# A change to a kernel

A Trainium2 kernel in Tile. Each change is traced through the code before it is run; then its result is given, and at the end why.

## The inputs

From the reference program:

~~~python
D_MODEL = 1024
BATCH = 1
SEQ = 4096
DEPTH = 1
DEC_BATCH = 8
DEC_SEQ = 16
PAST_LEN = 1024
CHUNK = 64
MIX_WIDTH = D_MODEL
POOL_WINDOWS = (2, 4, 8, 16)
POOL_GROUP_DIM = D_MODEL // 16
POOL_WIDTH = len(POOL_WINDOWS) * POOL_GROUP_DIM
POOL_HIST = max(POOL_WINDOWS) - 1
CONV_WIDTH = 3 * D_MODEL // 8
CONV_K = 3
CONV_HIST = CONV_K - 1
GMLP_WIDTH = 3 * D_MODEL // 8
GMLP_HEADS = 6
GMLP_HEAD_DIM = GMLP_WIDTH // GMLP_HEADS
GMLP_CHUNK = 128
SPLIT_SIZES = (POOL_WIDTH, POOL_WIDTH,
               CONV_WIDTH, CONV_WIDTH, CONV_WIDTH, CONV_WIDTH,
               GMLP_WIDTH, GMLP_WIDTH, GMLP_WIDTH)
PROJ_WIDTH = sum(SPLIT_SIZES)
EPS = 1e-6
kernel_name = "hybrid_pool_conv_gmlp_stream_step"
_drawn_inputs = setup_inputs
def setup_inputs(seed: int = 0) -> dict:
    key = jax.random.key(seed)
    ks = jax.random.split(key, 20)
    nrm = lambda k, s, sc: jax.random.normal(k, s, jnp.float32) * sc
    D = D_MODEL
    return {
        "x_prompt": nrm(ks[0], (BATCH, SEQ, D), 1.0),
        "x_sample": nrm(ks[1], (DEC_BATCH, DEC_SEQ, D), 1.0),
        "state_pool": nrm(ks[2], (DEPTH, DEC_BATCH, POOL_HIST, POOL_WIDTH), 1.0),
        "state_conv": nrm(ks[3], (DEPTH, DEC_BATCH, CONV_HIST, CONV_WIDTH), 1.0),
        "c_prompt": nrm(ks[4], (BATCH, D), 1.0),
        "c_sample": nrm(ks[5], (DEC_BATCH, D), 1.0),
        "norm_g": 1.0 + nrm(ks[6], (DEPTH, D), 0.05),
        "w_ada": nrm(ks[7], (DEPTH, D, 3 * D), 0.5 * D ** -0.5),
        "b_ada": nrm(ks[8], (DEPTH, 3 * D), 0.02),
        "w_in": nrm(ks[9], (DEPTH, D, PROJ_WIDTH), D ** -0.5),
        "w_pool": nrm(ks[10], (DEPTH, len(POOL_WINDOWS), POOL_GROUP_DIM, POOL_GROUP_DIM), POOL_GROUP_DIM ** -0.5),
        "pool_scale": 1.0 + nrm(ks[11], (DEPTH, POOL_WIDTH), 0.1),
        "w_conv": nrm(ks[12], (DEPTH, CONV_K, CONV_WIDTH), CONV_K ** -0.5),
        "v_norm_g": 1.0 + nrm(ks[13], (DEPTH, GMLP_WIDTH), 0.05),
        "v_norm_b": nrm(ks[14], (DEPTH, GMLP_WIDTH), 0.02),
        "w_s": nrm(ks[15], (DEPTH, GMLP_HEADS, GMLP_CHUNK, GMLP_CHUNK), GMLP_CHUNK ** -0.5),
        "b_s": 1.0 + nrm(ks[16], (DEPTH, GMLP_HEADS, GMLP_CHUNK), 0.1),
        "w_out": nrm(ks[17], (DEPTH, MIX_WIDTH, D), MIX_WIDTH ** -0.5),
        "final_norm_g": 1.0 + nrm(ks[18], (D,), 0.05),
    }
def setup_inputs(seed=0):
    import zlib
    import numpy as np
    out = dict(_drawn_inputs(seed))
    spreads = {}
    factors = {'state_pool': 3.742, 'pool_scale': 6.36, 'v_norm_b': 2.963, 'b_s': 4.077}
    for name, (base, spread) in spreads.items():
        noise = np.random.default_rng([zlib.crc32(name.encode()), seed]).standard_normal(out[name].shape)
        drawn = base * np.exp(spread * noise) if base else spread * noise
        out[name] = __import__('jax').numpy.asarray(drawn.astype(out[name].dtype))
    for name, factor in factors.items():
        out[name] = (out[name] * factor).astype(out[name].dtype)
    return out
~~~

## The kernel

This version passes the check below.

~~~python
from contextlib import ExitStack
import numpy as np
import concourse.bass as bass
import concourse.tile as tile
from concourse import mybir
from concourse._compat import with_exitstack
from concourse.masks import make_identity
F32 = mybir.dt.float32
F16 = mybir.dt.float16
BF16 = mybir.dt.bfloat16
I32 = mybir.dt.int32
AF = mybir.ActivationFunctionType
ALU = mybir.AluOpType
AX = mybir.AxisListType
P = 128
D = 1024
KT = D // P
SEQ = 4096
NB = 8
ND = 16
TB = 2
BT = TB * P
NPB = SEQ // BT
EPS = 1e-6
WINDOWS = (2, 4, 8, 16)
HIST = 15
MAGIC = 0x5F3759DF
PARTS = ((0, 0), (0, 1), (1, 0))
COLS = dict(p=0, zp=256, gb=512, gc=896, hx=1280, zc=1664, u=2048, v=2432, zg=2816)
class Blk:
    def __init__(self, i):
        self.i = i
        self.dec = i == NPB
        self.n = P if self.dec else BT
        self.tt = self.n // P
        self.last = i == NPB - 1
@with_exitstack
def trunk_kernel(ctx, tc, x, xs, xT, xsT, cT, wada, bada, badag, ng, win, winpT, wout, wpool, pscale, wconv,
                 lng, lnb, lngr, lnbr, wsT, wsS, bsr, bsS, fg, stp, stc, csel, cexp, ccnt, cinv,
                 y, ys, npp, ncp, nps, ncs, nvs):
    nc = tc.nc
    gsd = nc.dram_tensor("gate_s", (P, D), F32, kind="Internal").ap()
    pool = lambda name, bufs, **kw: ctx.enter_context(tc.tile_pool(name=name, bufs=bufs, **kw))
    wts = pool("wts", 1)
    con = pool("con", 1)
    hlp = pool("hlp", 2)
    yfp = pool("yfp", 1)
    xp = pool("xp", 4)
    tp = pool("tp", 2)
    sm = pool("sm", 3)
    psp = pool("psp", 8, space=bass.MemoryType.PSUM)
    def psum(name):
        return psp.tile([P, 512], F32, tag="ps", name=name)
    def pow2(m, inv, s):
        u = sm.tile([P, 4], I32, tag="p2u", name="p2u")[:, :m.shape[1]]
        nc.vector.tensor_scalar(u, m.bitcast(I32), 1, 0x3F800000, ALU.logical_shift_right, ALU.bitwise_and)
        nc.vector.tensor_scalar(s.bitcast(I32), u, -1, 204 * 2 ** 23, ALU.mult, ALU.add)
        nc.vector.tensor_scalar(inv.bitcast(I32), u, 50 * 2 ** 23, None, ALU.add)
    def rsqrt(v, n):
        def new(name):
            return temp(name, n) if n > 8 else sm.tile([P, n], F32, tag=name, name=name)
        t = new("rs_t").bitcast(I32)
        nc.vector.tensor_scalar(t, v.bitcast(I32), 1, None, ALU.logical_shift_right)
        r = new("rs_r")
        nc.vector.tensor_scalar(r.bitcast(I32), t, -1, MAGIC, ALU.mult, ALU.add)
        y = new("rs_y")
        nc.vector.tensor_scalar(y, v, -0.5, None, ALU.mult)
        for _ in range(3):
            q = new("rs_q")
            nc.vector.tensor_tensor(q, r, r, ALU.mult)
            nc.vector.tensor_tensor(q, q, y, ALU.mult)
            r2 = new("rs_r")
            nc.vector.scalar_tensor_tensor(r2, q, 1.5, r, ALU.add, ALU.mult)
            r = r2
        return r
    def allsum(m, n=1):
        mb = sm.tile([P, 4], BF16, tag="asum", name="asum")[:, :n]
        with nc.allow_low_precision(reason="half the exponent of the sum is all that is used"):
            nc.vector.tensor_reduce(mb, m.rearrange("p (n w) -> p n w", n=n), AX.X, ALU.add)
        ps = psum("ps_sum")[:, :n]
        nc.tensor.matmul(ps, ones, mb, start=True, stop=True)
        return ps
    def split(dst_hi, dst_lo, src, s, pool=False, alone=False):
        if alone:
            nc.scalar.activation(src, src, AF.Identity, scale=s)
            nc.scalar.copy(dst_hi, src)
            nc.gpsimd.tensor_tensor(dst_lo, src, dst_hi, ALU.subtract)
            return
        if pool:
            nc.gpsimd.tensor_scalar(dst_hi, src, s, 1.0, ALU.mult, ALU.mult)
        else:
            nc.scalar.activation(dst_hi, src, AF.Identity, scale=s)
        nc.vector.scalar_tensor_tensor(dst_lo, src, s, dst_hi, ALU.mult, ALU.subtract)
    def bound(out, src):
        junk = wide("junk").bitcast(BF16)[:, :src.shape[1] * src.shape[2]].rearrange("p (a b) -> p a b", a=src.shape[1])
        nc.scalar.activation(junk, src, AF.Square, accum_out=out)
    def absmax(out, src, axis=AX.X):
        nc.vector.tensor_reduce(out, src, axis, ALU.max, apply_absolute_value=True)
    def temp(name, n, dtype=F32):
        return tp.tile([P, BT], dtype, tag="tt", name=name, bufs=9)[:, :n]
    def wide(name):
        return tp.tile([P, 2 * BT], F32, tag="xk", name=name, bufs=3)
    def seg(ap, f=ND):
        return ap.rearrange("p (s f) -> p s f", f=f)
    ones = con.tile([P, P], BF16, name="ones")
    nc.vector.memset(ones, 1.0)
    ident = con.tile([P, P], F32, name="ident")
    make_identity(nc, ident)
    def load(ap, shape, name, queue=None):
        t = con.tile(shape, F32, name=name)
        (queue or nc.sync).dma_start(t, ap)
        return t
    c_sb = load(cT, [P, KT, 32], "c_sb", nc.scalar)
    sel = load(csel, [P, NB + 1], "sel", nc.scalar)
    ba = load(bada, [P, 24], "ba", nc.scalar)
    g_in = load(ng, [P, KT], "g_in", nc.scalar)
    def xrows(k, t):
        return xs if k.dec else x[(k.i * TB + t) * P:(k.i * TB + t + 1) * P, :]
    def load_stats(k):
        ss = sm.tile([P, k.tt], F32, tag="ss", name="ss")
        for t in range(k.tt):
            xt = xp.tile([P, D], F32, tag="x", name="xt")
            nc.sync.dma_start(xt, xrows(k, t))
            nc.scalar.activation(xt, xt, AF.Square, accum_out=ss[:, t:t + 1])
        v = sm.tile([P, k.tt], F32, tag="msq", name="msq")
        nc.vector.tensor_scalar(v, ss, 1.0 / D, EPS, ALU.mult, ALU.add)
        return rsqrt(v, k.tt)
    blocks = [Blk(i) for i in range(NPB + 1)]
    order = [(g, j) for j in range(2) for g in ("gc", "hx", "gb", "zc")] + [("v", 0)]
    order += [(g, 2) for g in ("gc", "hx", "gb", "zc")] + [(g, j) for g in ("p", "zp") for j in range(2)]
    order += [(g, j) for j in range(3) for g in ("u", "zg")]
    width = lambda f: 3 if f[0] == "v" else 1
    slot = {f: sum(map(width, order[:i])) for i, f in enumerate(order)}
    NW, AHEAD = 25, 8
    LA, SC = 5, 6
    HP = 1
    RA, FO = 2, 6
    ALT = 20
    wall = wts.tile([P, NW + 8, 2 * KT * P], F16, name="wall")
    def parts(at, n):
        return wall[:, at:at + n, :].rearrange("p n c -> p (n c)").rearrange("p (a k c) -> p a k c", a=2, k=KT)
    def raw(at, n=1):
        return wall[:, at:at + n, :].rearrange("p n c -> p (n c)").bitcast(F32).rearrange("p (k c) -> p k c", k=KT)
    def w_load(f):
        for i in range(width(f)):
            src = winpT[f[1]] if f[0] == "p" else win[COLS[f[0]] // P + f[1] + i]
            nc.sync.dma_start(raw(slot[f] + i + AHEAD), src)
    state = {"at": 0}
    nc.scalar.activation(c_sb, c_sb, AF.Silu)
    nc.vector.tensor_scalar(ba[:, 8:16], ba[:, 8:16], 1.0, None, ALU.add)
    def ada_load(ch):
        st = raw(NW + 4 * (ch % 2) if ch > 1 else 4 * ch, 4)
        cuts = (0, 4, 6, 8) if ch == 1 else (0, 4, 8)
        for a, z in zip(cuts, cuts[1:]):
            nc.sync.dma_start(st[:, a:z, :], wada[ch, :, a:z, :])
        return st
    def ada_chunk(st):
        ps = psum("ps_ada")
        for k in range(KT):
            j = 32 * (k % 4)
            nc.tensor.matmul(ps[j:j + 32, :], c_sb[:, k, :], st[:, k, :], start=k < 4, stop=k >= 4,
                             tile_position=(0, j))
        t = wide("t_ada")
        nc.scalar.copy(t, ps)
        return t
    Am = con.tile([P, KT, NB + 1], F32, name="Am")
    Bm = con.tile([P, KT, NB + 1], F32, name="Bm")
    ih = con.tile([P, 1], F32, name="ih")
    sh = con.tile([P, 1], F32, name="sh")
    def hprep(b, r):
        n = b.n
        ps = psum("ps_r")
        for t in range(b.tt):
            nc.tensor.transpose(ps[:, t * P:(t + 1) * P], r[:, t:t + 1].broadcast_to([P, P]), ident)
        h = hlp.tile([P, 2, KT, BT], F16, tag="hl", name="h")
        for k2 in range(KT // 2):
            xk = wide("xk")[:, :2 * n].rearrange("p (a b) -> p a b", a=2)
            nc.sync.dma_start(xk, xsT[:, 2 * k2:2 * k2 + 2, :] if b.dec else xT[b.i, :, 2 * k2:2 * k2 + 2, :])
            for e in range(2):
                k = 2 * k2 + e
                t = temp("ht", n)
                hi, lo = h[:, 0, k, :n], h[:, 1, k, :n]
                if not b.dec:
                    A, B = Am[:, k, NB:NB + 1], Bm[:, k, NB:NB + 1]
                    nc.vector.scalar_tensor_tensor(t, xk[:, e, :], A, ps[:, :n], ALU.mult, ALU.mult)
                    nc.scalar.activation(hi, t, AF.Identity, bias=B)
                    nc.vector.scalar_tensor_tensor(lo, t, B, hi, ALU.add, ALU.subtract)
                else:
                    sh3 = [P, NB, ND]
                    A = Am[:, k, 0:NB].unsqueeze(2).broadcast_to(sh3)
                    B = Bm[:, k, 0:NB].unsqueeze(2).broadcast_to(sh3)
                    nc.vector.tensor_tensor(seg(t), seg(xk[:, e, :]), A, ALU.mult)
                    nc.vector.tensor_tensor(t, t, ps[:, :n], ALU.mult)
                    nc.vector.tensor_tensor(seg(t), seg(t), B, ALU.add)
                    nc.scalar.copy(hi, t)
                    nc.vector.tensor_tensor(lo, t, hi, ALU.subtract)
        if b.dec:
            nc.gpsimd.tensor_copy(h[:, :, :, n:n + ND], state["tail"])
        return h
    def normalise0(x0):
        one = wide("one")[:, :P]
        nc.vector.memset(one, 1.0)
        ps = psum("ps_r")[:, :BT]
        for q in range(2):
            sq = xp.tile([P, 4, BT], F32, tag="x", name="sq")
            nc.scalar.activation(sq, x0[:, 4 * q:4 * q + 4, :], AF.Square)
            for k in range(4):
                nc.tensor.matmul(ps, one, sq[:, k, :], start=q == 0 and k == 0, stop=q == 1 and k == 3)
        v = temp("msq", BT)
        nc.vector.tensor_scalar(v, ps, 1.0 / D, EPS, ALU.mult, ALU.add)
        r = rsqrt(v, BT)
        nc.vector.tensor_tensor(x0, x0, r.unsqueeze(1).broadcast_to([P, KT, BT]), ALU.mult)
    def hprep0(x0):
        h = hlp.tile([P, 2, KT, BT], F16, tag="hl", name="h")
        with tc.high_priority():
            for k in range(KT):
                t, hi = temp("ht", BT), h[:, 0, k, :]
                A, B = Am[:, k, NB:NB + 1], Bm[:, k, NB:NB + 1]
                nc.scalar.activation(hi, x0[:, k, :], AF.Identity, scale=A, bias=B)
                nc.vector.tensor_scalar(t, x0[:, k, :], A, B, ALU.mult, ALU.add)
                (nc.gpsimd if k % 2 else nc.vector).tensor_tensor(h[:, 1, k, :], t, hi, ALU.subtract)
        return h
    w_hl, w_inv = {}, {}
    at_v = order.index(("v", 0))
    groups = [order[0:1], order[1:2]] + [order[i:i + 2] for i in range(2, at_v, 2)] + [order[at_v:at_v + 1]]
    groups += [order[i:i + 2] for i in range(at_v + 1, len(order), 2)]
    def fold(i, st):
        pss = []
        for hf in range(2):
            ps = psum("ps_fold").rearrange("p (k c) -> p k c", k=4)
            for k in range(4):
                nc.tensor.matmul(ps[:, k, :], st[:, 4 * hf + k, :], state["G"]["wpool"][:, i, :], start=True, stop=True)
            pss.append(ps)
        for hf in range(2):
            nc.scalar.copy(st[:, 4 * hf:4 * hf + 4, :], pss[hf])
    def unfold():
        m = sm.tile([P, 4], F32, tag="wm", name="wm")
        sts = []
        for i in range(2):
            st = xp.tile([P, KT, P], F32, tag="x", name="st_p")
            nc.sync.dma_start(st, win[COLS["p"] // P + i])
            bound(m[:, i:i + 1], st)
            sts.append(st)
        inv = con.tile([P, 2], F32, name="pinv")
        s = sm.tile([P, 2], F32, tag="ps", name="ps", bufs=1)
        pow2(allsum(m[:, 0:2], 2), inv, s)
        nc.vector.tensor_scalar(inv, inv, ih, None, ALU.mult)
        for i in range(2):
            w = parts(slot[("p", i)], 1)
            split(w[:, 0], w[:, 1], sts[i], s[:, i:i + 1])
            w_inv[("p", i)] = inv[:, i:i + 1]
    squares = con.tile([P, NW], F32, name="wsq")
    w_s = con.tile([P, len(order)], F32, name="w_s")
    w_i = con.tile([P, len(order)], F32, name="w_i")
    done = {"bound": 0, "scale": 0, "split": 0}
    def bound_next():
        i = done["bound"]
        f = order[i]
        for e in range(slot[f], slot[f] + width(f)):
            bound(squares[:, e:e + 1], raw(e + AHEAD))
        done["bound"] += 1
    def scale_next():
        i, n = done["scale"], len(groups[0])
        fs = groups.pop(0)
        a = slot[fs[0]]
        inv, s = w_i[:, i:i + n], w_s[:, i:i + n]
        pow2(allsum(squares[:, a:a + n * width(fs[0])], n), inv, s)
        nc.vector.tensor_scalar(inv, inv, ih, None, ALU.mult)
        done["scale"] += n
    def split_next():
        i = done["split"]
        f = order[i]
        w = parts(slot[f], width(f))
        for e in range(width(f)):
            cols = slice(e * P, (e + 1) * P)
            split(w[:, 0, :, cols], w[:, 1, :, cols], raw(slot[f] + e + AHEAD), w_s[:, i:i + 1],
                  pool=(slot[f] + e) % 4 < 3, alone=slot[f] >= ALT and slot[f] % 2 == 0)
        w_hl[f], w_inv[f] = w, w_i[:, i:i + 1]
        done["split"] += 1
    def prep_to(bounds, splits):
        while done["scale"] < min(splits, len(order)):
            scale_next()
        while done["split"] < min(splits, len(order)):
            split_next()
        while done["bound"] < min(bounds, len(order)):
            bound_next()
    def prep_after(b, f):
        if b.i:
            return
        i = order.index(f) + 1
        if i == FO:
            for e in range(2):
                fold(e, raw(slot[("p", e)] + AHEAD))
        splits = i + min(LA, RA + i)
        bounds = max(splits, splits + SC)
        at_p = order.index(("p", 0))
        if i < FO:
            bounds = min(bounds, at_p)
        if i <= FO:
            splits = min(splits, at_p)
        prep_to(bounds, splits)
    def small_weights():
        g = {}
        g["wpool"] = load(wpool, [P, 2, P], "wpool_sb")
        g["pscale"] = load(pscale, [P, 2], "pscale_sb")
        g["wconv"] = load(wconv, [P, 3, 3], "wconv_sb")
        g["stc"] = load(stc, [P, 3, NB, 2], "stc_sb")
        g["cinv"] = load(cinv, [P, 2], "cinv_sb")
        g["ccnt"] = load(ccnt, [P, 2, ND], "ccnt_sb")
        lg = load(lng, [P, 6], "lng_sb")
        lb = load(lnb, [P, 6], "lnb_sb")
        g["qh"] = con.tile([P, 3, 2], F32, name="qh")
        g["ph"] = con.tile([P, 2, HIST], F32, name="ph")
        nc.vector.memset(g["qh"], 0.0)
        nc.vector.memset(g["ph"], 0.0)
        g["lg"], g["lb"] = lg, lb
        return g
    def mixer(g, dec):
        st = xp.tile([P, 6, P], F32, tag="x", name="st_ws")
        nc.sync.dma_start(st, wsS if dec else wsT)
        if not dec:
            nc.vector.memset(st[64:128, :, 0:64], 0.0)
        m = sm.tile([P, 1], F32, tag="wsm", name="wsm", bufs=1)
        bound(m, st)
        inv = sm.tile([P, 1], F32, tag="wsi", name="wsi", bufs=1)
        s = sm.tile([P, 1], F32, tag="wss", name="wss", bufs=1)
        pow2(allsum(m), inv, s)
        w = con.tile([P, 2, 6, P], F16, tag="ws", name="ws")
        split(w[:, 0], w[:, 1], st, s)
        gc = con.tile([P, 6], F32, tag="wsg", name="wsg")
        nc.vector.tensor_scalar(gc, g["lg"], inv, 2.0 ** -10, ALU.mult, ALU.mult)
        bias = con.tile([P, 6, P], F32, tag="wsb", name="wsb")
        nc.sync.dma_start(bias, (bsS if dec else bsr).broadcast_to([P, 6, P]))
        return w, gc, bias, inv
    def mixer_bias(g):
        w, _, bias, inv = g["mixer"]
        lbs = sm.tile([P, 6], F32, tag="lbs", name="lbs", bufs=1)
        nc.vector.tensor_scalar(lbs, g["lb"], inv, None, ALU.mult)
        one = wide("one").bitcast(F16)[:, :P]
        nc.vector.memset(one, 1.0)
        for i in range(2):
            ps = psum("ps_rs")
            for a in range(2):
                nc.tensor.matmul(ps[:, 0:384], one, w[:, a, 3 * i:3 * i + 3, :], start=a == 0, stop=a == 1)
            for j in range(3):
                e = 3 * i + j
                nc.vector.scalar_tensor_tensor(bias[:, e, :], ps[:, j * P:(j + 1) * P], lbs[:, e:e + 1],
                                               bias[:, e, :], ALU.mult, ALU.add)
    def gates(hf, t, g):
        hs = slice(hf * 512, hf * 512 + 512)
        ex = wide("ex")[:, :2 * P].rearrange("p (a b) -> p a b", a=2)
        nc.sync.dma_start(ex, cexp)
        for i in range(2):
            gt = g["gp"][:, hs] if i == 0 else wide("gate_s")
            nc.sync.dma_start(gt, badag[:, hs].broadcast_to([P, 512]))
            ps = psum("ps_gate")
            nc.tensor.matmul(ps, ex[:, i, :], t, start=True, stop=True)
            nc.vector.tensor_tensor(gt, ps, gt, ALU.add)
            if i:
                nc.scalar.dma_start(gsd[:, hs], gt)
    def out_load(hf):
        m = sm.tile([P, 4], F32, tag="wom", name="wom", bufs=1)
        sts = []
        for q in range(4):
            st = xp.tile([P, 2, 512], F32, tag="x", name="st_wo")
            nc.sync.dma_start(st, wout[hf, :, 2 * q:2 * q + 2, :])
            bound(m[:, q:q + 1], st)
            sts.append(st)
        return m, sts
    def out_weights(hf, g, m, sts):
        w = parts(NW + 4 * hf, 4)
        inv = con.tile([P, 1], F32, name=f"woinv{hf}")
        s = sm.tile([P, 1], F32, tag="ws", name="ws")
        pow2(allsum(m), inv, s)
        for q in range(4):
            split(w[:, 0, 2 * q:2 * q + 2, :], w[:, 1, 2 * q:2 * q + 2, :], sts[q], s)
        g["w"].append(w)
        g["inv"].append(inv)
    def proj(b, f, h, n=None):
        n = n or b.n
        w = w_hl[f]
        ps = psum(f"z_{f[0]}")[:, :n]
        terms = [(a, c, k) for k in range(KT) for a, c in PARTS]
        if b.i == 0 and order.index(f) < 2:
            terms = [(a, c, k) for a, c in PARTS for k in range(KT)]
        for i, (a, c, k) in enumerate(terms):
            nc.tensor.matmul(ps, w[:, a, k, :], h[:, c, k, :n], start=i == 0, stop=i == 3 * KT - 1)
        prep_after(b, f)
        return ps
    def finish(b, k, a, s, ya, ym):
        (nc.gpsimd if b.i == 0 and k < 5 else nc.vector).tensor_tensor(ya[:, k, :b.n], a, s, ALU.mult)
        y_bound(k, ya[:, k, :b.n], ym, s)
    def y_bound(k, yk, ym, junk):
        nc.scalar.activation(junk, yk, AF.Square, accum_out=ym[:, k:k + 1])
    def conv_gate(b, j, h):
        ps = proj(b, ("gc", j), h)
        gc = temp("gc", b.n)
        nc.scalar.activation(gc, ps, AF.Identity, scale=w_inv[("gc", j)])
        return gc
    def conv_tile(b, j, h, ya, ym, gc=None):
        G = state["G"]
        n = b.n
        wc = G["wconv"]
        gc = gc or conv_gate(b, j, h)
        ps = proj(b, ("hx", j), h)
        ci = w_inv[("hx", j)]
        q = tp.tile([P, BT + 2], F32, tag="q", name="q", bufs=2)
        c = temp("c", n)
        if not b.dec:
            q, cv, gv, pv = q[:, :n + 2], c, gc, ps
            at = lambda i: q[:, i:i + n]
            hist = q[:, 0:2]
            nc.gpsimd.tensor_copy(hist, G["qh"][:, j, :])
        else:
            q = q[:, :NB * (ND + 2)].rearrange("p (s f) -> p s f", f=ND + 2)
            cv, gv, pv = seg(c), seg(gc), seg(ps)
            at = lambda i: q[:, :, i:i + ND]
            nc.gpsimd.tensor_copy(q[:, :, 0:2], G["stc"][:, j])
        nc.vector.scalar_tensor_tensor(at(2), pv, ci, gv, ALU.mult, ALU.mult)
        if b.dec:
            nc.scalar.dma_start(ncs[:, j], q[:, :, ND:])
        else:
            nc.gpsimd.tensor_copy(G["qh"][:, j, :], q[:, n:n + 2])
        nc.scalar.activation(cv, at(2), AF.Identity, scale=wc[:, j, 2:3])
        for i in (1, 0):
            nc.vector.scalar_tensor_tensor(cv, at(i), wc[:, j, i:i + 1], cv, ALU.mult, ALU.add)
        ps = proj(b, ("gb", j), h)
        nc.vector.scalar_tensor_tensor(c, ps, w_inv[("gb", j)], c, ALU.mult, ALU.mult)
        ps = proj(b, ("zc", j), h)
        s = temp("sz", n)
        nc.scalar.activation(s, ps, AF.Silu, scale=w_inv[("zc", j)])
        finish(b, 2 + j, c, s, ya, ym)
    def pool_in(b, i, h):
        G = state["G"]
        n = b.n
        ps = proj(b, ("p", i), h, n + ND if b.dec else n)
        wi = w_inv[("p", i)]
        d = temp("d", n)
        def ext(name):
            t = tp.tile([P, BT + 16], F32, tag="pw", name=name, bufs=5)
            return t[:, :n + 16] if not b.dec else t[:, :NB * 32].rearrange("p (s f) -> p s f", f=32)
        pe = ext("pe")
        cut = (lambda t, a, z=None: t[:, a:z]) if not b.dec else (lambda t, a, z=None: t[:, :, a:z])
        if not b.dec:
            nc.gpsimd.tensor_copy(pe[:, 1:16], G["ph"][:, i, :])
            nc.scalar.activation(pe[:, 16:], ps, AF.Identity, scale=wi)
            nc.gpsimd.tensor_copy(G["ph"][:, i, :], pe[:, n + 1:])
            dv = d
        else:
            nc.sync.dma_start(pe[:, :, 1:16], stp[:, i])
            nc.scalar.activation(pe[:, :, 16:], seg(ps[:, :n]), AF.Identity, scale=wi)
            nc.scalar.activation(G["ph"][:, i, :], ps[:, n + 1:], AF.Identity, scale=wi)
            nc.scalar.dma_start(nps[:, i], pe[:, :, 17:])
            dv = seg(d)
        depth = (2, 4)[i]
        sums, lo = [pe], 1
        for e in range(depth):
            w = 1 << e
            lo += w
            s = ext("pw")
            nc.gpsimd.tensor_tensor(cut(s, lo), cut(sums[-1], lo), cut(sums[-1], lo - w, -w), ALU.add)
            sums.append(s)
        for e, rows in ((depth - 1, slice(0, 64)), (depth, slice(64, 128))):
            s = sums[e]
            nc.vector.scalar_tensor_tensor(dv[rows], cut(s, 16)[rows], G["cinv"][rows, i:i + 1],
                                           cut(pe, 16)[rows], ALU.mult, ALU.subtract)
            if b.i == 0:
                f = sm.tile([P, ND], F32, tag="cf", name="cf", bufs=1)
                nc.vector.tensor_tensor(f[rows], s[rows, 16:32], G["ccnt"][rows, i, :], ALU.mult)
                nc.vector.tensor_tensor(d[rows, 0:ND], f[rows], pe[rows, 16:32], ALU.subtract)
        return d
    def pool_out(b, i, d, h, ya, ym):
        G = state["G"]
        n = b.n
        if b.dec:
            ps = psum("ps_pl")[:, :n]
            nc.tensor.matmul(ps, G["wpool"][:, i, :], d, start=True, stop=True)
            d = ps
        ps = proj(b, ("zp", i), h)
        s = temp("sz", n)
        nc.scalar.activation(s, ps, AF.Silu, scale=w_inv[("zp", i)])
        nc.vector.scalar_tensor_tensor(ya[:, i, :n], d, G["pscale"][:, i:i + 1], s, ALU.mult, ALU.mult)
        y_bound(i, ya[:, i, :n], ym, s)
    def gmlp_v(b, h):
        f = ("v", 0)
        w, c = w_hl[f], w_inv[f]
        if b.i == 0:
            state["cv2"] = con.tile([P, 1], F32, name="cv2")
            nc.vector.tensor_tensor(state["cv2"], c, c, ALU.mult)
        vh = tp.tile([P, 2, 6, b.tt, 64], F16, tag="vh", name="vh", bufs=1)
        st = sm.tile([P, TB, 6], F32, tag="bst", name="bst", bufs=1)
        mv = sm.tile([P, TB, 2], F32, tag="bmv", name="bmv", bufs=1)
        pss = []
        for t in range(b.tt):
            ps = psum("z_v")[:, :384]
            i = 0
            for k in range(KT):
                for a, e in PARTS:
                    nc.tensor.matmul(ps, h[:, a, k, t * P:(t + 1) * P], w[:, e, k, :], start=i == 0, stop=i == 3 * KT - 1)
                    i += 1
            nc.vector.bn_stats(st[:, t, :], ps)
            nc.vector.bn_aggr(mv[:, t, :], st[:, t, :])
            pss.append(ps)
        prep_after(b, f)
        if True:
            tt = b.tt
            var = sm.tile([P, tt], F32, tag="var", name="var", bufs=1)
            nc.vector.tensor_scalar(var, mv[:, :tt, 1], state["cv2"], EPS, ALU.mult, ALU.add)
            r = rsqrt(var, tt)
            a = sm.tile([P, tt], F32, tag="va", name="va", bufs=1)
            nb = sm.tile([P, tt], F32, tag="vb", name="vb", bufs=1)
            nc.vector.tensor_scalar(a, r, c, 2.0 ** 10, ALU.mult, ALU.mult)
            nc.vector.scalar_tensor_tensor(nb, mv[:, :tt, 0], -1.0, a, ALU.mult, ALU.mult)
            for t in range(tt):
                v = tp.tile([P, 384], F32, tag="v32", name="v32", bufs=2)
                nc.vector.tensor_scalar(v, pss[t], a[:, t:t + 1], nb[:, t:t + 1], ALU.mult, ALU.add)
                v3 = seg(v, 64)
                nc.scalar.copy(vh[:, 0, :, t, :], v3)
                nc.vector.tensor_tensor(vh[:, 1, :, t, :], v3, vh[:, 0, :, t, :], ALU.subtract)
                if b.dec:
                    gb = xp.tile([P, 2, 384], F32, tag="x", name="gb_ln")
                    nc.sync.dma_start(gb[:, 0, :], lngr.broadcast_to([P, 384]))
                    nc.sync.dma_start(gb[:, 1, :], lnbr.broadcast_to([P, 384]))
                    vn = tp.tile([P, 384], F32, tag="v32", name="vn", bufs=2)
                    nc.vector.scalar_tensor_tensor(vn, v, 2.0 ** -10, gb[:, 0, :], ALU.mult, ALU.mult)
                    nc.vector.tensor_tensor(vn, vn, gb[:, 1, :], ALU.add)
                    nc.scalar.dma_start(nvs, vn)
        return vh
    def gmlp_mix(b, i, vh):
        G = state["G"]
        ps = psum("ps_mix")
        m = temp("mix", b.n)
        w, gc, bias, _ = G["mixer"]
        for e in range(2):
            hd = 2 * i + e
            o = ps[:, e * P:(e + 1) * P]
            for n, (a, c) in enumerate(PARTS):
                st = vh[:, a, hd, :, :] if not b.dec else vh[:, a, 2 * i:2 * i + 2, 0, :]
                nc.tensor.matmul(o, st, w[:, c, hd, :], start=n == 0, stop=n == 2)
            to = slice(64 * e, 64 * e + 64)
            for t in range(b.tt):
                of = to if b.dec else slice(64 * t, 64 * t + 64)
                nc.vector.scalar_tensor_tensor(m[to, t * P:(t + 1) * P], o[of], gc[of, hd:hd + 1],
                                               bias[of, hd, :], ALU.mult, ALU.add)
        return m
    def gmlp_out(b, i, m, h, ya, ym):
        n = b.n
        ps = proj(b, ("u", i), h)
        nc.vector.scalar_tensor_tensor(m, ps, w_inv[("u", i)], m, ALU.mult, ALU.mult)
        ps = proj(b, ("zg", i), h)
        s = temp("sz", n)
        nc.scalar.activation(s, ps, AF.Silu, scale=w_inv[("zg", i)])
        finish(b, 5 + i, m, s, ya, ym)
    def in_block(b, h):
        ym = sm.tile([P, KT], F32, tag="ym", name="ym")
        if b.i == 0:
            state["O"] = O = {"w": [], "inv": [], "gp": con.tile([P, D], F32, name="gate_p")}
            O["fg"] = con.tile([P, D], F32, name="fgain")
        gc = conv_gate(b, 0, h)
        if b.i == 1:
            state["pending"]()
        ya = yfp.tile([P, KT, BT], F32, tag="y", name="ya")
        conv_tile(b, 0, h, ya, ym, gc)
        if b.i == 1:
            t = ada_chunk(state["gate"][0])
            wo = out_load(0)
        conv_tile(b, 1, h, ya, ym)
        if b.i == 1:
            gates(0, t, state["O"])
            out_weights(0, state["O"], *wo)
        vh = gmlp_v(b, h)
        if b.i == 0:
            state["G"]["mixer"] = mixer(state["G"], False)
        if b.dec:
            state["G"]["mixer"] = mixer(state["G"], True)
        if b.i == 1:
            t = ada_chunk(state["gate"][1])
            wo = out_load(1)
        if b.dec:
            ds = [pool_in(b, i, h) for i in range(2)]
        conv_tile(b, 2, h, ya, ym)
        if b.i == 1:
            gates(1, t, state["O"])
            out_weights(1, state["O"], *wo)
        if not b.dec:
            ds = [pool_in(b, i, h) for i in range(2)]
        for i in range(2):
            pool_out(b, i, ds[i], h, ya, ym)
        if b.i == 0 or b.dec:
            mixer_bias(state["G"])
        if b.i == 0:
            nc.sync.dma_start(O["fg"], fg.broadcast_to([P, D]))
        for i in range(3):
            if b.i == 0 and i == HP:
                state["h"] = hprep(blocks[1], load_stats(blocks[1]))
            m = gmlp_mix(b, i, vh)
            gmlp_out(b, i, m, h, ya, ym)
        if b.last:
            nc.scalar.dma_start(ncp, state["G"]["qh"])
            state["tail"] = con.tile([P, 2, KT, ND], F16, name="tail")
            nc.gpsimd.tensor_copy(state["tail"], h[:, :, :, BT - ND:])
            unfold()
        if b.dec:
            nc.scalar.dma_start(npp, state["G"]["ph"])
        return ya, ym
    def scale_y(ym):
        iy = sm.tile([P, 1], F32, tag="iy", name="iy")
        sy = sm.tile([P, 1], F32, tag="sy", name="sy")
        pow2(allsum(ym), iy, sy)
        return iy, sy
    def split_y(b, ya, sy):
        yh = hlp.tile([P, 2, KT, BT], F16, tag="hl", name="yh")
        for k in range(KT):
            split(yh[:, 0, k, :b.n], yh[:, 1, k, :b.n], ya[:, k, :b.n], sy)
        return yh
    def out_block(b, yh, iy, mid=None):
        O = state["O"]
        io = sm.tile([P, 2], F32, tag="io", name="io")
        for hf in range(2):
            nc.vector.tensor_tensor(io[:, hf:hf + 1], iy, O["inv"][hf], ALU.mult)
        gate = O["gp"]
        if b.dec:
            gate = xp.tile([P, D], F32, tag="x", name="gate_s")
            nc.sync.dma_start(gate, gsd)
        cuts = (0, 512, 768, D) if b.dec else (0, 512, D)
        for t in range(b.tt):
            xt = xp.tile([P, D], F32, tag="x", name="xr")
            nc.sync.dma_start(xt, xrows(b, t))
            for c0, c1 in zip(cuts, cuts[1:]):
                hf, at = c0 // 512, slice(c0 % 512, c0 % 512 + c1 - c0)
                ps = psum("ps_o")[:, :c1 - c0]
                w = O["w"][hf]
                i = 0
                for k in range(KT):
                    for a, c in PARTS:
                        nc.tensor.matmul(ps, yh[:, a, k, t * P:(t + 1) * P], w[:, c, k, at], start=i == 0, stop=i == 3 * KT - 1)
                        i += 1
                if mid and t == 1 and c0 == 0:
                    mid()
                hs = slice(c0, c1)
                nc.vector.scalar_tensor_tensor(ps, ps, io[:, hf:hf + 1], gate[:, hs], ALU.mult, ALU.mult)
                nc.vector.tensor_tensor(xt[:, hs], ps, xt[:, hs], ALU.add)
            if b.dec:
                continue
            ss = sm.tile([P, 1], F32, tag="oss", name="oss")
            junk = wide("junk")
            nc.scalar.activation(junk.bitcast(BF16), xt, AF.Square, accum_out=ss)
            v = sm.tile([P, 1], F32, tag="omsq", name="omsq")
            nc.vector.tensor_scalar(v, ss, 1.0 / D, EPS, ALU.mult, ALU.add)
            r = rsqrt(v, 1)
            nc.vector.scalar_tensor_tensor(xt, xt, r, O["fg"], ALU.mult, ALU.mult)
            nc.scalar.dma_start(y[(b.i * TB + t) * P:(b.i * TB + t + 1) * P, :], xt)
        if not b.dec:
            return
        ss = sm.tile([P, 3], F32, tag="oss3", name="oss3", bufs=1)
        for i, (c0, c1) in enumerate(zip(cuts, cuts[1:])):
            junk = wide("junk").bitcast(BF16)
            nc.scalar.activation(junk[:, c0:c1], xt[:, c0:c1], AF.Square, accum_out=ss[:, i:i + 1])
            nc.gpsimd.tensor_tensor(xt[:, c0:c1], xt[:, c0:c1], O["fg"][:, c0:c1], ALU.mult)
        v = sm.tile([P, 1], F32, tag="omsq", name="omsq")
        nc.vector.tensor_reduce(v, ss, AX.X, ALU.add)
        nc.vector.tensor_scalar(v, v, 1.0 / D, EPS, ALU.mult, ALU.add)
        r = rsqrt(v, 1)
        nc.vector.tensor_scalar(xt[:, :512], xt[:, :512], r, None, ALU.mult)
        nc.sync.dma_start(ys[:, :512], xt[:, :512])
        nc.scalar.activation(xt[:, 512:], xt[:, 512:], AF.Identity, scale=r)
        nc.scalar.dma_start(ys[:, 512:], xt[:, 512:])
    def modulate():
        chunks = (2, 3, 0, 1)
        loaded = [ada_load(2)]
        x0 = yfp.tile([P, KT, BT], F32, tag="y", name="x0")
        nc.sync.dma_start(x0, xT[0])
        loaded += [ada_load(ch) for ch in chunks[1:]]
        normalise0(x0)
        bd = sm.tile([P, 4], F32, tag="bd", name="bd", bufs=1)
        t = ada_chunk(loaded[0])
        for n, ch in enumerate(chunks):
            t_next = ada_chunk(loaded[n + 1]) if n < 3 else None
            ps = psum("ps_mod")
            pv = ps[:, 0:64].rearrange("p (a b) -> p a b", a=4)[:, :, 0:NB + 1]
            for i in range(4):
                nc.tensor.matmul(pv[:, i, :], t[:, i * P:(i + 1) * P], sel, start=True, stop=True)
            t = t_next
            half = slice(ch % 2 * 4, ch % 2 * 4 + 4)
            bias = ba[:, ch * 4:ch * 4 + 4].unsqueeze(2).broadcast_to([P, 4, NB + 1])
            M = Am if ch >= 2 else Bm
            dst = M[:, half, :]
            nc.vector.tensor_tensor(dst, pv, bias, ALU.add)
            if ch >= 2:
                gv = g_in[:, half].unsqueeze(2).broadcast_to([P, 4, NB + 1])
                nc.vector.tensor_tensor(dst, dst, gv, ALU.mult)
            absmax(bd[:, n:n + 1], dst, AX.XY)
        for n, f in enumerate(order):
            w_load(f)
            if n == 3:
                state["G"] = small_weights()
        nc.vector.scalar_tensor_tensor(bd, bd, 2048.0, bd, ALU.mult, ALU.mult)
        pow2(allsum(bd), ih, sh)
        nc.vector.tensor_scalar(Am, Am, sh, None, ALU.mult)
        nc.vector.tensor_scalar(Bm, Bm, sh, None, ALU.mult)
        return x0
    prev = None
    with tc.manual_schedule(engines={mybir.EngineType.SP}):
        x0 = modulate()
        with tc.high_priority():
            prep_to(2, 0)
            prep_to(4, 2)
        h = hprep0(x0)
        ya, ym = in_block(blocks[0], h)
        state["gate"] = [ada_load(4), ada_load(5)]
    for b in blocks:
        if b.i > 0:
            ya, ym = in_block(b, h)
        if b.i == 0:
            h = state["h"]
        elif not b.dec:
            nb = blocks[b.i + 1]
            h = hprep(nb, load_stats(nb))
        got = {}
        def mid(b=b, ya=ya, ym=ym, got=got):
            got["iy"], got["sy"] = scale_y(ym)
            if b.dec:
                got["yh"] = split_y(b, ya, got["sy"])
            elif b.i == 0:
                state["y0"] = split_y(b, ya, got["sy"]), got["iy"]
        if b.i == 0:
            state["pending"] = mid
            continue
        if b.i == 1:
            prev = (blocks[0], *state["y0"])
        out_block(*prev, mid)
        prev = (b, got["yh"] if b.dec else split_y(b, ya, got["sy"]), got["iy"])
    out_block(*prev)
def kernel(x_prompt, x_sample, state_pool, state_conv, c_prompt, c_sample, norm_g, w_ada, b_ada,
           w_in, w_pool, pool_scale, w_conv, v_norm_g, v_norm_b, w_s, b_s, w_out, final_norm_g):
    import concourse.bacc as _bacc
    import concourse.tile as _tile
    from concourse import mybir as _mybir
    from concourse.bass_utils import run_bass_kernel_spmd as _run
    f = np.asarray
    cont = np.ascontiguousarray
    xp, xs = f(x_prompt)[0], f(x_sample).reshape(NB * ND, D)
    cc = np.concatenate([f(c_sample), f(c_prompt), np.zeros((32 - NB - 1, D), np.float32)], axis=0)
    col = lambda a, n: cont(f(a).reshape(n, P).T)
    ws = f(w_s)[0]
    wsS = np.zeros((P, 6, P), np.float32)
    for s in range(NB):
        sl = slice(s * ND, s * ND + ND)
        wsS[sl, :, sl] = ws[:, :ND, :ND].transpose(2, 0, 1)
    wp = f(w_pool)[0]
    wpb = np.zeros((P, 2, P), np.float32)
    for gi in range(4):
        sl = slice((gi % 2) * 64, (gi % 2) * 64 + 64)
        wpb[sl, gi // 2, sl] = wp[gi]
    bs = f(b_s)[0]
    twice = lambda a: cont(np.concatenate([f(a).reshape(6, 64).T] * 2, axis=0))
    csel = np.zeros((P, NB + 1), np.float32)
    cexp = np.zeros((P, 2, P), np.float32)
    for j in range(4):
        csel[32 * j + np.arange(NB + 1), np.arange(NB + 1)] = 1.0
        cexp[32 * j + NB, 0, :] = 1.0
        cexp[32 * j + np.arange(P) // ND, 1, np.arange(P)] = 1.0
    win_of = np.array([[WINDOWS[2 * i + p // 64] for i in range(2)] for p in range(P)])
    cinv = (1.0 / win_of).astype(np.float32)
    ccnt = (1.0 / np.minimum(np.arange(ND)[None, None, :] + 1, win_of[:, :, None])).astype(np.float32)
    ins = dict(
        x=xp, xs=xs,
        xT=cont(xp.reshape(NPB, BT, KT, P).transpose(0, 3, 2, 1)),
        xsT=cont(xs.reshape(P, KT, P).transpose(2, 1, 0)),
        cT=cont(cc.reshape(32, KT, P).transpose(2, 1, 0)),
        wada=cont(f(w_ada)[0].reshape(KT, P, 6, 512).transpose(2, 1, 0, 3)),
        bada=col(b_ada, 24),
        badag=f(b_ada)[:, 2 * D:],
        ng=col(norm_g, KT),
        win=cont(f(w_in)[0].reshape(KT, P, 25, P).transpose(2, 1, 0, 3)),
        winpT=cont(f(w_in)[0][:, :2 * P].reshape(KT, P, 2, P).transpose(2, 3, 0, 1)),
        wout=cont(f(w_out)[0].reshape(KT, P, 2, 512).transpose(2, 1, 0, 3)),
        wpool=wpb,
        pscale=col(pool_scale, 2),
        wconv=cont(f(w_conv)[0].reshape(3, 3, P).transpose(2, 1, 0)),
        lng=twice(v_norm_g),
        lnb=twice(v_norm_b),
        lngr=f(v_norm_g),
        lnbr=f(v_norm_b),
        wsT=cont(ws.transpose(2, 0, 1)),
        wsS=wsS,
        bsr=bs.reshape(1, 6, P),
        bsS=np.tile(bs[:, :ND], (1, NB)).reshape(1, 6, P),
        fg=f(final_norm_g).reshape(1, D),
        stp=cont(f(state_pool)[0].reshape(NB, HIST, 2, P).transpose(3, 2, 0, 1)),
        stc=cont(f(state_conv)[0].reshape(NB, 2, 3, P).transpose(3, 2, 0, 1)),
        csel=csel, cexp=cexp, ccnt=ccnt, cinv=cinv,
    )
    outs = dict(y=(SEQ, D), ys=(P, D), npp=(P, 2, HIST), ncp=(P, 3, 2), nps=(P, 2, NB, HIST),
                ncs=(P, 3, NB, 2), nvs=(P, 384))
    nc = _bacc.Bacc("TRN2", target_bir_lowering=False, num_devices=1, dynamic_dma_scratch_size=1024)
    arrays, args = {}, []
    for name, a in ins.items():
        a = cont(a)
        arrays[f"in_{name}"] = a
        args.append(nc.dram_tensor(f"in_{name}", a.shape, _mybir.dt.from_np(a.dtype), kind="ExternalInput").ap())
    for name, shape in outs.items():
        args.append(nc.dram_tensor(f"out_{name}", shape, F32, kind="ExternalOutput").ap())
    with _tile.TileContext(nc, schedule_with_timeline_sim=True) as tc:
        trunk_kernel(tc, *args)
    r = _run(nc, [arrays], core_ids=[0])
    got = {name: r.results[0][f"out_{name}"] for name in outs}
    y_prompt = got["y"][None]
    y_sample = got["ys"].reshape(NB, ND, D)
    npool_p = got["npp"].transpose(2, 1, 0).reshape(1, 1, HIST, 256)
    nconv_p = got["ncp"].transpose(2, 1, 0).reshape(1, 1, 2, 384)
    npool_s = got["nps"].transpose(2, 3, 1, 0).reshape(1, NB, HIST, 256)
    nconv_s = got["ncs"].transpose(2, 3, 1, 0).reshape(1, NB, 2, 384)
    nv_s = got["nvs"].reshape(1, NB, ND, 384)
    return tuple(cont(a) for a in (y_prompt, y_sample, npool_p, nconv_p, npool_s, nconv_s, nv_s))
~~~

## The check

Each version is built for the chip and then run in the instruction-level simulator with its race detector on. The run must end, and the outputs must be finite and agree with the reference within bounds. A version can fail by a data race, a semaphore race, a deadlock, NaN or inf, wrong values, a read of memory that it has not written, or a refusal by the build. The simulator fills memory that was never written with NaN and refuses most reads of bytes that still belong to an earlier tile. Tile gives a tile its slot at its first write; tiles of one tag take their slots in the order in which the code first writes them, while other ready work may be reordered; a deadlock over slots is found when the kernel is built. The race detector takes semaphore waits and drains, with what follows from them, as order. Queue order serves between TensorE's matmuls and transposes, except in the row-tile case below; on another engine it does not order a compute instruction's write after an earlier compute instruction's read, whatever the distance. It also counts as data races, when nothing orders them, two engines on one PSUM bank and 32-partition quadrant, reads included; two matmuls from different row tiles of one tiling mode into one bank and quadrant; and two Pool instructions in which different Q7 cores both read or both write the same 16 partitions, the cores being counted from each operand's start partition. A wait on an engine's compute instruction covers its earlier compute instructions. Most reads of SBUF or PSUM bytes last written under another tensor's name are refused, padding included.

## Change 1, to the kernel above

~~~diff
--- before.py
+++ after.py
@@ -67,8 +67,11 @@
         nc.vector.tensor_scalar(y, v, -0.5, None, ALU.mult)
         for _ in range(3):
             q = new("rs_q")
-            nc.vector.tensor_tensor(q, r, r, ALU.mult)
-            nc.vector.tensor_tensor(q, q, y, ALU.mult)
+            if n == 1:
+                nc.vector.scalar_tensor_tensor(q, r, r, y, ALU.mult, ALU.mult)
+            else:
+                nc.vector.tensor_tensor(q, r, r, ALU.mult)
+                nc.vector.tensor_tensor(q, q, y, ALU.mult)
             r2 = new("rs_r")
             nc.vector.scalar_tensor_tensor(r2, q, 1.5, r, ALU.add, ALU.mult)
             r = r2
@@ -132,9 +135,9 @@
     width = lambda f: 3 if f[0] == "v" else 1
     slot = {f: sum(map(width, order[:i])) for i, f in enumerate(order)}
     NW, AHEAD = 25, 8
-    LA, SC = 5, 6
+    LA, SC = 4, 6
     HP = 1
-    RA, FO = 2, 6
+    RA, FO = 3, 6
     ALT = 20
     wall = wts.tile([P, NW + 8, 2 * KT * P], F16, name="wall")
     def parts(at, n):
@@ -212,13 +215,12 @@
         nc.vector.tensor_tensor(x0, x0, r.unsqueeze(1).broadcast_to([P, KT, BT]), ALU.mult)
     def hprep0(x0):
         h = hlp.tile([P, 2, KT, BT], F16, tag="hl", name="h")
-        with tc.high_priority():
-            for k in range(KT):
-                t, hi = temp("ht", BT), h[:, 0, k, :]
-                A, B = Am[:, k, NB:NB + 1], Bm[:, k, NB:NB + 1]
-                nc.scalar.activation(hi, x0[:, k, :], AF.Identity, scale=A, bias=B)
-                nc.vector.tensor_scalar(t, x0[:, k, :], A, B, ALU.mult, ALU.add)
-                (nc.gpsimd if k % 2 else nc.vector).tensor_tensor(h[:, 1, k, :], t, hi, ALU.subtract)
+        for k in range(KT):
+            t, hi = temp("ht", BT), h[:, 0, k, :]
+            A, B = Am[:, k, NB:NB + 1], Bm[:, k, NB:NB + 1]
+            nc.scalar.activation(hi, x0[:, k, :], AF.Identity, scale=A, bias=B)
+            nc.vector.tensor_scalar(t, x0[:, k, :], A, B, ALU.mult, ALU.add)
+            (nc.gpsimd if k % 2 else nc.vector).tensor_tensor(h[:, 1, k, :], t, hi, ALU.subtract)
         return h
     w_hl, w_inv = {}, {}
     at_v = order.index(("v", 0))
@@ -426,10 +428,14 @@
             nc.vector.scalar_tensor_tensor(cv, at(i), wc[:, j, i:i + 1], cv, ALU.mult, ALU.add)
         ps = proj(b, ("gb", j), h)
         nc.vector.scalar_tensor_tensor(c, ps, w_inv[("gb", j)], c, ALU.mult, ALU.mult)
+        if ya is None:
+            state["pending"]()
+            ya = yfp.tile([P, KT, BT], F32, tag="y", name="ya")
         ps = proj(b, ("zc", j), h)
         s = temp("sz", n)
         nc.scalar.activation(s, ps, AF.Silu, scale=w_inv[("zc", j)])
         finish(b, 2 + j, c, s, ya, ym)
+        return ya
     def pool_in(b, i, h):
         G = state["G"]
         n = b.n
@@ -502,29 +508,28 @@
             nc.vector.bn_aggr(mv[:, t, :], st[:, t, :])
             pss.append(ps)
         prep_after(b, f)
-        if True:
-            tt = b.tt
-            var = sm.tile([P, tt], F32, tag="var", name="var", bufs=1)
-            nc.vector.tensor_scalar(var, mv[:, :tt, 1], state["cv2"], EPS, ALU.mult, ALU.add)
-            r = rsqrt(var, tt)
-            a = sm.tile([P, tt], F32, tag="va", name="va", bufs=1)
-            nb = sm.tile([P, tt], F32, tag="vb", name="vb", bufs=1)
-            nc.vector.tensor_scalar(a, r, c, 2.0 ** 10, ALU.mult, ALU.mult)
-            nc.vector.scalar_tensor_tensor(nb, mv[:, :tt, 0], -1.0, a, ALU.mult, ALU.mult)
-            for t in range(tt):
-                v = tp.tile([P, 384], F32, tag="v32", name="v32", bufs=2)
-                nc.vector.tensor_scalar(v, pss[t], a[:, t:t + 1], nb[:, t:t + 1], ALU.mult, ALU.add)
-                v3 = seg(v, 64)
-                nc.scalar.copy(vh[:, 0, :, t, :], v3)
-                nc.vector.tensor_tensor(vh[:, 1, :, t, :], v3, vh[:, 0, :, t, :], ALU.subtract)
-                if b.dec:
-                    gb = xp.tile([P, 2, 384], F32, tag="x", name="gb_ln")
-                    nc.sync.dma_start(gb[:, 0, :], lngr.broadcast_to([P, 384]))
-                    nc.sync.dma_start(gb[:, 1, :], lnbr.broadcast_to([P, 384]))
-                    vn = tp.tile([P, 384], F32, tag="v32", name="vn", bufs=2)
-                    nc.vector.scalar_tensor_tensor(vn, v, 2.0 ** -10, gb[:, 0, :], ALU.mult, ALU.mult)
-                    nc.vector.tensor_tensor(vn, vn, gb[:, 1, :], ALU.add)
-                    nc.scalar.dma_start(nvs, vn)
+        tt = b.tt
+        var = sm.tile([P, tt], F32, tag="var", name="var", bufs=1)
+        nc.vector.tensor_scalar(var, mv[:, :tt, 1], state["cv2"], EPS, ALU.mult, ALU.add)
+        r = rsqrt(var, tt)
+        a = sm.tile([P, tt], F32, tag="va", name="va", bufs=1)
+        nb = sm.tile([P, tt], F32, tag="vb", name="vb", bufs=1)
+        nc.vector.tensor_scalar(a, r, c, 2.0 ** 10, ALU.mult, ALU.mult)
+        nc.vector.scalar_tensor_tensor(nb, mv[:, :tt, 0], -1.0, a, ALU.mult, ALU.mult)
+        for t in range(tt):
+            v = tp.tile([P, 384], F32, tag="v32", name="v32", bufs=2)
+            nc.vector.tensor_scalar(v, pss[t], a[:, t:t + 1], nb[:, t:t + 1], ALU.mult, ALU.add)
+            v3 = seg(v, 64)
+            nc.scalar.copy(vh[:, 0, :, t, :], v3)
+            nc.vector.tensor_tensor(vh[:, 1, :, t, :], v3, vh[:, 0, :, t, :], ALU.subtract)
+            if b.dec:
+                gb = xp.tile([P, 2, 384], F32, tag="x", name="gb_ln")
+                nc.sync.dma_start(gb[:, 0, :], lngr.broadcast_to([P, 384]))
+                nc.sync.dma_start(gb[:, 1, :], lnbr.broadcast_to([P, 384]))
+                vn = tp.tile([P, 384], F32, tag="v32", name="vn", bufs=2)
+                nc.vector.scalar_tensor_tensor(vn, v, 2.0 ** -10, gb[:, 0, :], ALU.mult, ALU.mult)
+                nc.vector.tensor_tensor(vn, vn, gb[:, 1, :], ALU.add)
+                nc.scalar.dma_start(nvs, vn)
         return vh
     def gmlp_mix(b, i, vh):
         G = state["G"]
@@ -557,10 +562,8 @@
             state["O"] = O = {"w": [], "inv": [], "gp": con.tile([P, D], F32, name="gate_p")}
             O["fg"] = con.tile([P, D], F32, name="fgain")
         gc = conv_gate(b, 0, h)
-        if b.i == 1:
-            state["pending"]()
-        ya = yfp.tile([P, KT, BT], F32, tag="y", name="ya")
-        conv_tile(b, 0, h, ya, ym, gc)
+        ya = None if b.i == 1 else yfp.tile([P, KT, BT], F32, tag="y", name="ya")
+        ya = conv_tile(b, 0, h, ya, ym, gc)
         if b.i == 1:
             t = ada_chunk(state["gate"][0])
             wo = out_load(0)
@@ -622,7 +625,7 @@
         if b.dec:
             gate = xp.tile([P, D], F32, tag="x", name="gate_s")
             nc.sync.dma_start(gate, gsd)
-        cuts = (0, 512, 768, D) if b.dec else (0, 512, D)
+        cuts = (0, 512, 896, D) if b.dec else (0, 512, D)
         for t in range(b.tt):
             xt = xp.tile([P, D], F32, tag="x", name="xr")
             nc.sync.dma_start(xt, xrows(b, t))
@@ -657,9 +660,11 @@
             junk = wide("junk").bitcast(BF16)
             nc.scalar.activation(junk[:, c0:c1], xt[:, c0:c1], AF.Square, accum_out=ss[:, i:i + 1])
             nc.gpsimd.tensor_tensor(xt[:, c0:c1], xt[:, c0:c1], O["fg"][:, c0:c1], ALU.mult)
-        v = sm.tile([P, 1], F32, tag="omsq", name="omsq")
-        nc.vector.tensor_reduce(v, ss, AX.X, ALU.add)
-        nc.vector.tensor_scalar(v, v, 1.0 / D, EPS, ALU.mult, ALU.add)
+            if i == 1:
+                v = sm.tile([P, 1], F32, tag="omsq", name="omsq")
+                nc.vector.tensor_reduce(v, ss[:, 0:2], AX.X, ALU.add)
+                nc.vector.tensor_scalar(v, v, 1.0 / D, EPS, ALU.mult, ALU.add)
+        nc.vector.scalar_tensor_tensor(v, ss[:, 2:3], 1.0 / D, v, ALU.mult, ALU.add)
         r = rsqrt(v, 1)
         nc.vector.tensor_scalar(xt[:, :512], xt[:, :512], r, None, ALU.mult)
         nc.sync.dma_start(ys[:, :512], xt[:, :512])
@@ -702,10 +707,10 @@
     prev = None
     with tc.manual_schedule(engines={mybir.EngineType.SP}):
         x0 = modulate()
-        with tc.high_priority():
-            prep_to(2, 0)
-            prep_to(4, 2)
+        prep_to(2, 0)
+        prep_to(2, 2)
         h = hprep0(x0)
+        prep_to(5, 2)
         ya, ym = in_block(blocks[0], h)
         state["gate"] = [ada_load(4), ada_load(5)]
     for b in blocks:
~~~

### Trace

1. The hunks, in order.
 - `rsqrt`: for `n == 1`, two products become one `scalar_tensor_tensor`; tags `rs_q`, `rs_r`, `rs_y`.
 - `LA` goes 5 to 4, `RA` goes 2 to 3: they set the split and bound targets in `prep_after`; `squares`, `w_s`, `w_i`, `wall`.
 - `hprep0`: loses `tc.high_priority()`; tags `hl`, `tt`.
 - `conv_tile`: may call `state["pending"]()` and create `ya` after the `gb` product; returns `ya`. Tags `y`, `hl`, `ps`.
 - `gmlp_v`: `if True:` removed, body dedented.
 - `in_block`: `ya` starts as None for block 1.
 - `out_block`: decode cuts 768 to 896; the sum of `ss` is split in two.
 - Main: `prep_to(2, 0)`, `prep_to(2, 2)`, `hprep0`, `prep_to(5, 2)` replace `prep_to(2, 0)`, `prep_to(4, 2)`.

2. `rsqrt` with `n == 1`. Is the operand form legal? `r` is a [P, 1] F32 tile, so it can be both `in0` and the per-partition scalar; `y` is [P, 1]. The result is (r·r)·y, the same product as before. All are SBUF tiles on 128 partitions, so all start in the same quadrant. `r` and `y` are written earlier in the function under their own names, and Tile supplies the waits. The loop takes one `rs_q` and one `rs_r` per trip as before. Nothing wrong here.

3. The schedule constants, with `order` indices: gc0, hx0, gb0, zc0, gc1, hx1, gb1, zc1 are 0 to 7, v is 8, gc2, hx2, gb2, zc2 are 9 to 12, p0 is 13, the list has 23 entries. So `at_p` = 13. `groups` starts `order[0:1], order[1:2]`, then pairs from 2 while below `at_v` = 8: [2,3], [4,5], [6,7], then [8]. Slots 0 to 7 equal the indices, since only v has width 3.

4. `prep_to` runs three loops in the order scale, split, bound. Scaling therefore sees only the bounds made by earlier calls. `scale_next` pops a whole group and reads `squares[:, a:a + n * width(fs[0])]`. Question: is every such column written before?
 - `prep_to(2, 0)`: bounds 0, 1 write columns 0 and 1. bound = 2.
 - `prep_to(2, 2)`: scale pops [0] and [1], reading columns 0 and 1, both written. Splits 0 and 1. bound stays 2, scale = 2, split = 2.
 - `prep_to(5, 2)`: `done["scale"] < 2` is false, as is the split test; bounds run for 2, 3, 4. bound = 5, so columns 0 to 4 are written.

5. The first `prep_after` of block 0 comes from `conv_gate(b, 0, h)`, through `proj(b, ("gc", 0), h)`. There `i = order.index(f) + 1` = 1. `splits = i + min(LA, RA + i)` = 1 + min(4, 4) = 5. `bounds` = 11, under the cap 13. `i <= FO` leaves splits at 5. So the call is `prep_to(11, 5)`.
 - scale = 2 < 5: group [2,3], a = 2, n = 2, reads columns 2:4. Written. scale = 4.
 - scale = 4 < 5: group [4,5], a = 4, n = 2, reads `squares[:, 4:6]`. Column 4 was written in `prep_to(5, 2)`. Column 5 was not.
 - Only after the scale and split loops does the last loop call `bound_next` for index 5.

6. Could another line write column 5 first? `squares = con.tile([P, NW], F32, name="wsq")` is the only allocation, with no memset. `bound(squares[:, e:e + 1], ...)` in `bound_next` is the only writer, and its call for slot 5 comes later in the code. A reader written ahead of its writer gets no read-after-write edge from Tile; the later bound must follow the read instead. So `nc.vector.tensor_reduce(mb, m.rearrange(...))` in `allsum` reads 128 floats never written, on every schedule.

7. The old numbers confirm the mechanism: splits 1 + min(5, 3) = 4 with 4 bounds made, so only [2,3] was scaled, and [4,5] came in the following call, after the bounds reached 10. The pair granularity is what turns the new target of 5 into a demand for six columns.

8. What would follow numerically: a NaN in column 5 passes through the ones matmul into `pow2`. For bits 0x7FC00000, `u` becomes 0x3F800000, giving `s` = 2^-50, a finite but useless scale for hx1. That is a consequence of the read, and comes after it.

9. Block 1 `ya`. Do the block 0 readers of the single `y` slot precede the new tile? The call order is `state["pending"]()` and then `yfp.tile`, and `split_y` inside pending contains the last reads of the old `ya`. Between the old and new place only `hx` and `gb` projections and their temporaries come in; none writes `ya`. `yh` takes the `hl` slot of block 0's `h`, whose last readers are block 0's projections. `mid` is set as pending before block 1 begins. For other blocks `ya` is not None and the branch is skipped; later `conv_tile` calls ignore the return. Closed.

10. `hprep0` without the priority keeps its dependencies, and `prep_to(5, 2)` after it reads `raw(slot + 8)` rows filled by `w_load` in `modulate`. The `gmlp_v` dedent is the same code.

11. Decode tail: cuts (0, 512, 896, 1024) give widths 512, 384, 128; for the last, hf = 1 and `at` = 384:512, inside the half. At i = 1, `ss[:, 0:2]` is written, and `v` = sum/D + EPS; then `ss[:, 2:3]`/D is added with `v` as both `in1` and output at the same elements. The mean is right, with EPS once.

12. Forecast: the tail, the `ya` move and `rsqrt` hold. The certain fault, met in the first projection of block 0, is the read of `squares[:, 5]` before any write. The version should be stopped as a read of memory never written; NaN on the way is the nearest alternative label.

Verdict before the run: it reads memory that it has not written, or goes out of bounds (chance of passing: 3 in 100).

### Result

The version read memory that it had not written, or went out of bounds.

~~~text
RuntimeError: Attempt to read data for sbuf tensor wsq_101 (id: 17) accessed memory that's partially uninitialized
~~~

## Trying a fix

Steps 5 and 6 found this: `wsq_101` is the `squares` tile, named "wsq", and its uninitialized part is column 5 in the `squares[:, 4:6]` read. The repair must supply a sixth bound before `prep_to(11, 5)`; `prep_to(5, 2)` stops one short.

~~~diff
--- before.py
+++ after.py
@@ -711,5 +711,5 @@
         prep_to(2, 2)
         h = hprep0(x0)
-        prep_to(5, 2)
+        prep_to(6, 2)
         ya, ym = in_block(blocks[0], h)
         state["gate"] = [ada_load(4), ada_load(5)]
~~~

Six bounds now precede the first projection, so both columns of group [4,5] are written. That call raises bounds to 11; the next targets are 12, then 13, and every later group is bounded before its scale, p after `fold`. The added bound is only moved earlier, with one more short-lived `xk` tile before the projection. The late `ya` and the decode tail, not yet reached by a run, remain the main risk. Chance of passing: 88 in 100.

The patched version passed the check.

The pass confirms that six bounds before the first projection suffice under the check; the patched version was not run on a chip. It cures the fault: column 5 is now written before its pair is scaled. Every line of the change stays except the count 5, at the price of one bound placed earlier. By the code, `RA, FO = 2, 6` would also mend it, by giving up the raised `RA`: the first call would be `prep_to(10, 4)`, so a sixth bound was not the only repair. No hunk was tested alone.

## Why change 1 failed

The deciding rule is how Tile orders accesses, by the order in which the code writes them: a consumer placed ahead of the sole writer of its bytes gets no wait that could help, so code order must supply the value. Before the change the first target of 4 ended on a pair boundary, with four bounds already made. On a chip (not run) hx1's scale would be derived from leftover SBUF bytes and never recomputed, so its F16 weights could overflow or vanish.

The trace in hindsight. The forecast was right, by the true cause. Steps 5 and 6 decided it and hold. Step 8's bit pattern is an assumption about the NaN fill, not shown by the message. The patched version settles under the check the doubts on the moved `ya`, the `rsqrt` form, the unprioritised `hprep0` and the 896 cut, all of which it keeps. No second fault showed.

To carry over. When look-ahead constants or warm-up counts of a staged pipeline change, run its calls by hand from the first: round each target up to whole groups and check that every column the group reads was written earlier in the code, given the order of the stage loops.
